# Two transformer layers with latent and grouped attention and routed experts

A Trainium2 kernel in Tile, and a series of changes to it. Each change is traced through the code, then its result is given.

The kernel keeps the activations of 512 tokens in `xs` and runs two layers of attention, gated output projection and a 16-expert mixture with two experts per token. `Stream.load` loads weights by DMA and splits each into a high and a low part, so that `mm3` builds a product from three matmuls accumulated in PSUM. For the experts, `table` turns routing into row numbers and gate weights per slot, `gather` fetches token rows from `frows`, and `scatter` puts results into `yrows`. The unrolled loop over `e` handles the first `C` slots of each expert, while `fallback()` handles three further blocks in a conditional that holds a runtime loop. Tile orders the engines from tile accesses, and each tag's slot count bounds how many of its tiles live at once.

## The inputs

The reference program's inputs, by name, type and shape:

~~~text
x: float32 [1, 256, 1024]
c: float32 [1, 1024]
ctx: float32 [1, 256, 1024]
c_ctx: float32 [1024]
w_mod: float32 [2, 1024, 6144]
b_mod: float32 [2, 6144]
g_attn: float32 [2, 1024]
g_ffn: float32 [2, 1024]
w_in: float32 [2, 1024, 3232]
g_cq: float32 [2, 256]
w_uq: float32 [2, 256, 768]
g_ckv: float32 [2, 128]
w_ukv: float32 [2, 128, 1024]
g_qa: float32 [2, 96]
g_ka: float32 [2, 96]
g_qb: float32 [2, 64]
g_kb: float32 [2, 64]
w_oa: float32 [2, 512, 1024]
w_ob: float32 [2, 512, 1024]
w_out: float32 [2, 1024, 1024]
w_router: float32 [1024, 16]
b_router: float32 [16]
w_e_gate: float32 [2, 16, 1024, 512]
w_e_up: float32 [2, 16, 1024, 512]
w_e_down: float32 [2, 16, 512, 1024]
w_s_gate: float32 [2, 1024, 512]
w_s_up: float32 [2, 1024, 512]
w_s_down: float32 [2, 512, 1024]
~~~

## The kernel

This version passes the check below. Parts that the changes do not touch are left out, as marked.

~~~python
import math
from contextlib import ExitStack
import numpy as np
import concourse.bass as bass
import concourse.tile as tile
from concourse import mybir
from concourse.masks import make_identity
F32 = mybir.dt.float32
F32R = mybir.dt.float32r
I32 = mybir.dt.int32
AF = mybir.ActivationFunctionType
ALU = mybir.AluOpType
AX = mybir.AxisListType
PSUM = bass.MemoryType.PSUM
P = 128
D = 1024
KC = D // P
SEQ = 256
CTXN = 256
DEPTH = 2
GRID_W = 64
NH = 8
NOPE = 64
ROPE = 32
QK = NOPE + ROPE
HD = 64
KVL = 128
NE = 16
NG = 4
EPG = NE // NG
FF = 512
EPS = 1e-6
SCALE_A = QK ** -0.5
SCALE_B = HD ** -0.5
SLOTS = (128, 64)
AHEAD = 3
FB_AT = 4
NOROW = 4096
CH = 2048
class Stream:
    def __init__(self, tc, raw, parts=(), size=CH):
        self.nc, self.size = tc.nc, size
        self.rp = [p for p, n in raw for _ in range(n)]
        self.sp = [p for p, n in parts for _ in range(n)]
        self.nr = self.ns = 0
    def raw(self, src, kc, n):
        v = self.rp[self.nr % len(self.rp)].tile([P, CH], F32, tag="raw", name="raw")[:, :kc * n]
        self.nr += 1
        v = v.rearrange("p (k n) -> p k n", k=kc)
        self.nc.sync.dma_start(out=v, in_=src.rearrange("(k p) n -> p k n", p=P))
        return v
    def parts(self, n):
        hp, lp = self.sp[self.ns % len(self.sp)]
        self.ns += 1
        return (hp.tile([P, self.size], F32R, tag="hi", name="hi")[:, :n],
                lp.tile([P, self.size], F32R, tag="lo", name="lo")[:, :n])
    def load(self, src, kc, n):
        nc = self.nc
        v = self.raw(src, kc, n)
        st = min(kc, self.size // n)
        out = []
        for k0 in range(0, kc, st):
            h, lo = (a.rearrange("p (k n) -> p k n", k=st) for a in self.parts(st * n))
            nc.scalar.copy(out=h, in_=v[:, k0:k0 + st])
            nc.vector.tensor_tensor(out=lo, in0=v[:, k0:k0 + st], in1=h.bitcast(F32), op=ALU.subtract)
            out += [(h[:, k], lo[:, k]) for k in range(st)]
        return out
def build(tc, I, out, dbg=None):
    nc = tc.nc
    es = ExitStack()
    def pool(st, name, bufs=1, **kw):
        if kw.get("space") is None:
            kw["reuse_waits"] = "tile"
        return st.enter_context(tc.tile_pool(name=name, bufs=bufs, **kw))
# ... lines 75 to 81 left out
    TT = nc.vector.tensor_tensor
    TS = nc.vector.tensor_scalar
    GT = nc.gpsimd.tensor_tensor
    ACT = nc.scalar.activation
    def mm_bank(name="mm"):
        turn[0] = (turn[0] + 1) % 5
        return (ps if turn[0] in (1, 3) else pq).tile([P, 512], F32, tag="mm", name=name)
    def m2_bank(name="mm"):
        return ps.tile([P, 512], F32, tag="mm", name=name)
    def sc_bank(name="sc"):
        return pq.tile([P, 512], F32, tag="mm", name=name)
    def tr_bank(name="tr"):
        return pt.tile([P, 512], F32, tag="tr", name=name)
    def f(ap):
        return ap.bitcast(F32)
    def ct(shape, name, dt=F32):
        return cp.tile([P] + list(shape), dt, name=name)
# ... lines 99 to 124 left out
    xs = pool(es, "xs", side="right").tile([P, 4, D], F32, name="xs")
    for t in range(4):
        src = I["ctx"][0] if t < 2 else I["x"][0]
        nc.scalar.dma_start(out=xs[:, t], in_=src[(t % 2) * P:(t % 2) * P + P])
    i_es = ExitStack()
    ip = pool(i_es, "init", side="right")
    rows = ip.tile([P, P], F32, name="rows")
# ... lines 132 to 145 left out
    def gcol(l, k0, n):
        return cols[:, k0 + l * n:k0 + (l + 1) * n]
    TL = (512, 256)
    frows = [dp.tile([TL[l], D], F32, name=f"frows{l}") for l in range(DEPTH)]
    yrows = [dp.tile([2 * TL[l], D], F32, name=f"yrows{l}") for l in range(DEPTH)]
    NBLK = [TL[l] // SLOTS[l] for l in range(DEPTH)]
    tabd = [dp.tile([NBLK[l] - 1, NE * SLOTS[l] // P, P, 3], I32, name=f"tabd{l}") for l in range(DEPTH)]
    sgd = [dp.tile([16, P, TL[l]], F32, name=f"sgd{l}") for l in range(DEPTH)]
    sp = pool(es, "small", 2)
    rawp = (pool(es, "raw", 4), 4)
    def part_pools(st, name, n):
        return ((pool(st, "hi" + name, n), pool(st, "lo" + name, n)), n)
    xst = {}
    def mm3(o, ah, al, bh, bl, start, stop):
        nc.tensor.matmul(o, ah, bh, start=start, stop=False)
        nc.tensor.matmul(o, ah, bl, start=False, stop=False)
        nc.tensor.matmul(o, al, bh, start=False, stop=stop)
    def split(h, lo, src):
        nc.scalar.copy(out=h, in_=src)
        TT(out=lo, in0=src, in1=f(h), op=ALU.subtract)
    def rstd_of(dst, ss, n):
        TS(out=dst, in0=ss, scalar1=1.0 / n, scalar2=EPS, op0=ALU.mult, op1=ALU.add)
        GT(out=dst, in0=dst, in1=neghalf[:, :ss.shape[-1]], op=ALU.pow)
    modA, modB = {}, {}
    modsb = ct([2, 256], "modsb")
# ... lines 171 to 180 left out
    mrow = [dp.tile([4, 2, D], F32, name=f"mrow{l}") for l in range(DEPTH)]
    def put_row(l, v, src, ss):
        for s in ss:
            nc.gpsimd.dma_start(out=mrow[l][v, s].rearrange("(j f) -> j f", j=4),
                                in_=src.rearrange("(j r) f -> j r f", j=4)[:, 2 * l + s])
    def get_row(dst, l, v, s):
        nc.sync.dma_start(out=dst, in_=mrow[l][v, s:s + 1].to_broadcast([P, D]))
    def mod_piece(stm, l, i):
        box = []
        def step(k2):
            if k2 == 0:
                box.append(pm.tile([P, 256], F32, tag="md", name="md"))
                if i >= 2:
                    b = sp.tile([P, 256], F32, tag="mb", name="mb", bufs=1)
                    box.append(b)
                    nc.gpsimd.memset(b, 0.0)
                    for s in range(2):
                        nc.sync.dma_start(out=b.rearrange("(j r) f -> j r f", j=4)[:, 2 * l + s],
                                          in_=I["b_mod"][l].rearrange("(i j f) -> i j f", i=6, j=4)[i])
            w = stm.raw(I["w_mod"][l][2 * k2 * P:2 * (k2 + 1) * P, D * i:D * (i + 1)], 2, D)
            for kk in range(2):
                k = 2 * k2 + kk
                for j in range(4):
                    nc.tensor.matmul(box[0][32 * j:32 * j + 32, :], cs32[:, l, k, :], w[:, kk, 256 * j:256 * j + 256],
                                     start=k == 0, stop=k == KC - 1, tile_position=(0, 32 * j))
            if k2 == KC // 2 - 1:
                dst = modsb[:, i] if i < 2 else box[1]
                TT(out=dst, in0=box[0], in1=dst, op=ALU.add)
                if i == 4:
                    a2 = sp.tile([P, 256], F32, tag="a2", name="a2", bufs=1)
                    nc.vector.scalar_tensor_tensor(out=a2, in0=dst, scalar=1.0, in1=gfr,
                                                   op0=ALU.add, op1=ALU.mult)
                if i >= 2:
                    put_row(l, {2: 0, 4: 1, 3: 2, 5: 3}[i], a2 if i == 4 else dst, (0,) if l == DEPTH - 1 else (0, 1))
        return [lambda k2=k2: step(k2) for k2 in range(KC // 2)]
    def mod_cols(l):
        A = ct([2, KC], f"modA{l}")
        B = ct([2, KC], f"modB{l}")
# ... lines 219 to 230 left out
    def stream_of(t):
        return 1 if t < 2 else 0
    rst = ct([4, 2], "rst")
    def row_stat(t, jk):
        for c in range(2):
            ACT(jk, xs[:, t, 512 * c:512 * c + 512], AF.Square, accum_out=rst[:, t, c:c + 1])
        TT(out=rst[:, t, 0:1], in0=rst[:, t, 0:1], in1=rst[:, t, 1:2], op=ALU.add)
        rstd_of(rst[:, t, 0:1], rst[:, t, 0:1], D)
    def layer(l):
        last = l == DEPTH - 1
        NTQ = 2 if last else 4
        Q0 = 4 - NTQ
        T = NTQ * P
        qc = Q0 * P
        strs = (0,) if last else (0, 1)
        les = ExitStack()
        low = pool(les, f"low{l}")
        gq = low.tile([P, 2 * QK + 2 * HD], F32, name=f"gq{l}")
# ... lines 249 to 254 left out
        def h_tile(name, shape=(512,), dt=F32):
            n = int(np.prod(shape))
            t = hc.tile([P, 512], dt, tag="H", name=name, bufs=20)[:, :n]
            if len(shape) == 1:
                return t
            names = "abcd"[:len(shape)]
            return t.rearrange(f"p ({' '.join(names)}) -> p {' '.join(names)}", **dict(zip(names, shape)))
        def c_tile(name, dt=F32):
            return hc.tile([P, 512], dt, tag="C", name=name, bufs=6)
        def hs(shape, name):
            return hc.tile([P] + list(shape), F32, name=f"{name}{l}")
        a_es = ExitStack()
        sA = pool(a_es, f"S{l}")
        stA = Stream(tc, [rawp], [part_pools(a_es, f"A{l}", 5)], CH // 2)
        if l == 0:
            i_es.close()
            for t in range(4):
                row_stat(t, c_tile("jk"))
            for i in (0, 1):
                for st in mod_piece(stA, 0, i):
                    st()
        hh = sA.tile([P, KC, 512], F32R, name="hh")
        hl = sA.tile([P, KC, 512], F32R, name="hl")
        xn = {}
        for t in range(4):
            for c in range(2):
                xn[t, c] = h_tile(f"xn{t}{c}")
                TS(out=xn[t, c], in0=xs[:, t, 512 * c:512 * c + 512], scalar1=rst[:, t, 0:1], scalar2=None,
                   op0=ALU.mult)
        mod_cols(l)
        for t in range(4):
            s_ = stream_of(t)
            for c in range(2):
                tb = tr_bank()
                for k in range(4):
                    nc.tensor.transpose(tb[:, k * P:(k + 1) * P], xn[t, c][:, k * P:(k + 1) * P], ident)
                hr = c_tile("hr")
                for k in range(4):
                    kk = 4 * c + k
                    A_, B_ = modA[l][:, s_, kk:kk + 1], modB[l][:, s_, kk:kk + 1]
                    if k % 2 == 0:
                        ACT(hr[:, k * P:(k + 1) * P], tb[:, k * P:(k + 1) * P], AF.Identity, bias=B_, scale=A_)
                    else:
                        TS(out=hr[:, k * P:(k + 1) * P], in0=tb[:, k * P:(k + 1) * P], scalar1=A_, scalar2=B_,
                           op0=ALU.mult, op1=ALU.add)
                split(hh[:, 4 * c:4 * c + 4, t * P:(t + 1) * P], hl[:, 4 * c:4 * c + 4, t * P:(t + 1) * P],
                      hr.rearrange("p (k q) -> p k q", k=4))
        def proj(c0, n, tiles, evac):
            ws = [w for k0 in (0, 4) for w in stA.load(I["w_in"][l][k0 * P:(k0 + 4) * P, c0:c0 + n], 4, n)]
            for t in tiles:
                pb = mm_bank()
                for k in range(KC):
                    mm3(pb[:, :n], hh[:, k, t * P:(t + 1) * P], hl[:, k, t * P:(t + 1) * P],
                        *ws[k], k == 0, k == KC - 1)
                evac(t, pb[:, :n])
        ss1 = hs([8], "ss1")
        r1 = hs([8], "r1")
        kr = hs([4, ROPE], "kr")
        tok1 = [h_tile(f"tok1{t}") for t in range(4)]
        kvb = [h_tile(f"kvb{i}", (2, 256)) for i in range(2)]
        qb = {}
        def headnorm(src, dst):
            a, d = src.shape[1:]
            sq = hc.tile([P, 512], F32, tag="sq", name="sq", bufs=1)[:, :a * d].rearrange("p (a d) -> p a d", a=a)
            GT(out=sq, in0=src, in1=src, op=ALU.mult)
            nc.vector.tensor_reduce(out=dst, in_=sq, axis=AX.X, op=ALU.add)
        def rope_apply(x, tabc, tabs):
            nh, w = x.shape[1:]
            hw = w // 4
            m = hc.tile([P, 512], F32, tag="rp", name="rp", bufs=1)[:, :nh * w].rearrange("p (h w) -> p h w", h=nh)
            m2 = hc.tile([P, 512], F32, tag="rp2", name="rp2", bufs=1)[:, :nh * w].rearrange("p (h w) -> p h w", h=nh)
# ... lines 326 to 333 left out
        def fold(g, off, w, name):
            hw = w // 4
            c = hs([2, w], name + "c")
            s = hs([2, w], name + "s")
            GT(out=c, in0=rope[:, :, off:off + w], in1=g.unsqueeze(1).to_broadcast([P, 2, w]), op=ALU.mult)
            for a in range(2):
                for b in range(2):
                    d0 = a * 2 * hw + b * hw
                    s0 = a * 2 * hw + (1 - b) * hw
                    GT(out=s[:, :, d0:d0 + hw], in0=rope[:, :, off + w + d0:off + w + d0 + hw],
                       in1=g[:, s0:s0 + hw].unsqueeze(1).to_broadcast([P, 2, hw]), op=ALU.mult)
            return c, s
# ... lines 346 to 348 left out
        tkb = fold(gkb, 64, HD, "tkb")
        gkk = hs([QK], "gkk")
        nc.vector.tensor_copy(gkk, gka)
        TT(out=gkk[:, :NOPE], in0=gka[:, :NOPE], in1=gqa[:, :NOPE], op=ALU.mult)
        def flat(ap):
            return ap.rearrange("p a b -> p (a b)")
        def ev1(t, pb):
            nc.scalar.copy(out=tok1[t][:, 0:384], in_=pb[:, 0:384])
            nc.vector.tensor_copy(kr[:, t], pb[:, 384:416])
            jk = c_tile("jk")
            ACT(jk[:, :256], pb[:, 0:256], AF.Square, accum_out=ss1[:, t:t + 1])
            ACT(jk[:, 256:384], pb[:, 256:384], AF.Square, accum_out=ss1[:, 4 + t:5 + t])
        gssk, grk = hs([4, 2], "gssk"), hs([4, 2], "grk")
        gssq, grq, gnq = hs([4, 8], "gssq"), hs([4, 8], "grq"), hs([4, 8], "gnq")
        def ev3(t, pb):
            i, u = divmod(t, 2)
            nc.scalar.copy(out=kvb[i][:, u], in_=pb)
            headnorm(kvb[i][:, u, 0:128].rearrange("p (h d) -> p h d", h=2), gssk[:, t])
        def k_prep():
            rstd_of(flat(grk), flat(gssk), HD)
            for t in range(4):
                k3 = kvb[t // 2][:, t % 2, 0:128].rearrange("p (h d) -> p h d", h=2)
                TT(out=k3, in0=k3, in1=grk[:, t].unsqueeze(2).to_broadcast([P, 2, HD]), op=ALU.mult)
                if t < 2:
                    GT(out=k3, in0=k3, in1=gkb.unsqueeze(1).to_broadcast([P, 2, HD]), op=ALU.mult)
                else:
                    rope_apply(k3, tkb[0][:, t - 2], tkb[1][:, t - 2])
            kts = []
            for g in range(2):
                tb = tr_bank()
                for t in range(4):
                    kd = hc.tile([P, 2, HD], F32, tag="kd", name="kd", bufs=2)
# ... lines 381 to 388 left out
        def ev2(t, pb):
            qb[t] = h_tile(f"qb{t}", (8, HD))
            nc.scalar.copy(out=qb[t], in_=pb.rearrange("p (h d) -> p h d", h=8))
            headnorm(qb[t], gssq[:, t])
            rstd_of(grq[:, t], gssq[:, t], HD)
            TS(out=gnq[:, t], in0=grq[:, t], scalar1=-SCALE_B, scalar2=None, op0=ALU.mult)
            TS(out=grq[:, t], in0=grq[:, t], scalar1=SCALE_B, scalar2=None, op0=ALU.mult)
            if t < 2:
                GT(out=qb[t], in0=qb[t], in1=gqb.unsqueeze(1).to_broadcast([P, 8, HD]), op=ALU.mult)
            else:
                rope_apply(qb[t], tqb[0][:, t - 2], tqb[1][:, t - 2])
        proj(0, 416, range(4), ev1)
# ... lines 401 to 411 left out
        for j in range(3):
            tb = tr_bank()
            for t in range(4):
                nc.tensor.transpose(tb[:, t * P:(t + 1) * P], tok1[t][:, j * P:(j + 1) * P], ident)
            cT.append(c_tile(f"cT{j}", F32R))
            cTl.append(c_tile(f"cTl{j}", F32R))
            split(cT[j], cTl[j], tb)
        proj(928, 256, range(4), ev3)
        kts = k_prep()
        proj(416, 512, range(Q0, 4), ev2)
        def wgain(src, kc, n, g, name):
            v = stA.raw(src, kc, n)
            h, lo = (a.rearrange("p (k n) -> p k n", k=kc) for a in wtiles(name, kc * n))
            for k in range(kc):
                ACT(h[:, k], v[:, k], AF.Copy, scale=g[:, k:k + 1])
                nc.vector.scalar_tensor_tensor(out=lo[:, k], in0=v[:, k], scalar=g[:, k:k + 1], in1=f(h[:, k]),
                                               op0=ALU.mult, op1=ALU.subtract)
            return h, lo
        def mla_prep(q):
# ... lines 431 to 433 left out
            ssk = sp.tile([P, 2, 4], F32, tag="ssk", name="ssk")
            ssq = sp.tile([P, 2, 4], F32, tag="ssq", name="ssq")
            rk = sp.tile([P, 2, 4], F32, tag="rk", name="rk")
            rq = sp.tile([P, 2, 4], F32, tag="rq", name="rq")
            nq = sp.tile([P, 2, 4], F32, tag="nq", name="nq")
# ... lines 439 to 454 left out
            for i in range(2):
                kf = ka[i].rearrange("p a b d -> p (a b) d")
                TT(out=kf, in0=kf, in1=rk[:, i].unsqueeze(2).to_broadcast([P, 4, QK]), op=ALU.mult)
                w = QK if i == 0 else NOPE
                GT(out=kf[:, :, 0:w], in0=kf[:, :, 0:w], in1=gkk[:, 0:w].unsqueeze(1).to_broadcast([P, 4, w]),
                   op=ALU.mult)
            for u in range(2):
                rope_apply(ka[1][:, u, :, NOPE:], tka[0][:, u], tka[1][:, u])
            for i in range(Q0 // 2, 2):
# ... lines 464 to 474 left out
                TS(out=rq[:, i], in0=rq[:, i], scalar1=SCALE_A, scalar2=None, op0=ALU.mult)
            if not last:
                qf = qa[0].rearrange("p a b d -> p (a b) d")[:, :, NOPE:]
                GT(out=qf, in0=qf, in1=gqa[:, NOPE:].unsqueeze(1).to_broadcast([P, 4, ROPE]), op=ALU.mult)
# ... lines 479 to 481 left out
        def wtiles(name, n):
            return stA.parts(n)
        quarter = {q: mla_prep(q) for q in range(2)}
        for i4 in range(4):
            c0 = 1184 + i4 * 512
            ws = [w for k0 in (0, 4) for w in stA.load(I["w_in"][l][k0 * P:(k0 + 4) * P, c0:c0 + 512], 4, 512)]
            for j in range(4):
# ... lines 489 to 493 left out
                g = sA.tile([P, T], F32, tag="gst", name="gst", bufs=2)
# ... lines 495 to 499 left out
        oh = [op.tile([P, T], F32R, name=f"oh{i}") for i in range(8)]
        ol = [op.tile([P, T], F32R, name=f"ol{i}") for i in range(8)]
# ... lines 502 to 504 left out
        def wtiles(name, n):
            return [bp.tile([P, n], F32R, tag=name + c, name=name + c, bufs=1) for c in "hl"]
        def tiny(name, n=1):
            return sp.tile([P, n], F32, tag=name, name=name, bufs=4)
        def evac(i, o, src):
            (nc.scalar.copy if i % 2 == 0 else nc.vector.tensor_copy)(out=o, in_=src)
        def mla_pair(qa, ka, vv, rq, nq):
            kt, qt = [], []
            for h in range(2):
                for dst, src, t0, tag in ((kt, ka, 0, "kt"), (qt, qa, Q0, "qt")):
# ... lines 515 to 518 left out
                    dst.append(bp.tile([P, 512], F32, tag=tag, name=tag, bufs=4))
                    evac(h + len(qt), dst[h][:QK, :n], tb[:QK, :n])
            def qmm(j, pb, t, nkeys):
                c = (t - Q0) * P
                nc.tensor.matmul(pb, qt[j][:QK, c:c + P], kt[j][:QK, :nkeys], start=True, stop=True)
            def sel(a):
                a = a.rearrange("p i (u h) -> p (i u) h", u=2)
                return lambda j, t, n: a[:, t:t + n, j]
            return qmm, sel(rq), sel(nq), lambda j, t: vv[:, t, j]
        def gqa_pair(p_):
# ... lines 529 to 533 left out
            for j, (a, b) in enumerate(((0, 64), (64, 0))):
                q = bp.tile([P, 512], F32R, tag="qt", name="qs", bufs=4)
# ... lines 536 to 539 left out
            def qmm(j, pb, t, nkeys):
                c = (t - Q0) * P
                nc.tensor.matmul(pb, qs[j][:, c:c + P], kh[:, :nkeys], start=True, stop=False)
                nc.tensor.matmul(pb, qs[j][:, c:c + P], kl[:, :nkeys], start=False, stop=True)
            def sel(a):
                return lambda j, t, n: a[:, t:t + n, 2 * p_ + j]
            return (qmm, sel(grq), sel(gnq),
                    lambda j, t: kvb[t // 2][:, t % 2, 128 + 64 * g:192 + 64 * g])
        def probs(pair, t, n, nkeys):
            qmm, sc, nsc, vst = pair
            out_ = []
            for j in range(2):
# ... lines 552 to 558 left out
                pr = bp.tile([P, n, nkeys], F32, tag="pr", name="pr", bufs=8)
# ... lines 560 to 565 left out
        def values(pair, t, n, nkeys, prs, d):
# ... lines 567 to 569 left out
            for j in range(2):
# ... lines 571 to 575 left out
                pts.append(bp.tile([P, 512], F32, tag="pt", name="pt", bufs=4))
# ... lines 577 to 587 left out
        for pl, i in ([(0, 2), (0, 3), (0, 4), (0, 5), (1, 0), (1, 1)] if l == 0 else [(1, 2), (1, 3), (1, 4), (1, 5)]):
            fill += mod_piece(stB, pl, i)
        steps = [(i, *w) for i in order for w in [(2, 1, 512), (3, 1, 512)] + ([] if last else [(0, 2, 256)])]
        pairs, prq = {}, []
        nf = np_ = 0
        for n, (i, *w) in enumerate(steps):
            if i in prep_at and steps[n - 1][0] != i:
                quarter[prep_at[i]] = mla_prep(prep_at[i])
            while np_ < min(len(steps), n + AHEAD + 1):
                ip = steps[np_][0]
                if ip not in pairs:
                    pairs[ip] = gqa_pair(ip) if ip < 4 else mla_pair(*quarter[ip - 4])
                prq.append(probs(pairs[ip], *steps[np_][1:]))
                np_ += 1
# ... lines 602 to 608 left out
        les.close()
        if dbg is not None and dbg[0] == f"oT{l}":
            for i in range(8):
                nc.sync.dma_start(out=dbg[1][i * P:(i + 1) * P, :T], in_=f(oh[i]))
        w_es = ExitStack()
        wpool = part_pools(w_es, f"W{l}", 6)
        c_es = ExitStack()
        stC = Stream(tc, [rawp], [wpool] + ([part_pools(c_es, f"C{l}", 4)] if last else []), CH // 2)
        yp = pool(c_es, f"y{l}")
        yhl = [[yp.tile([P, T], F32R, name=f"y{p_}{i}") for i in range(8)] for p_ in "hl"]
        gt1 = {s: yp.tile([P, D], F32, name=f"gt1{s}") for s in strs}
# ... lines 620 to 624 left out
        for cg in range(2):
            wo = [stC.load(I[nm][l][:, cg * 512:(cg + 1) * 512], 4, 512) for nm in ("w_oa", "w_ob")]
            for j in range(4):
                i = cg * 4 + j
                sg = []
                for br in range(2):
                    s = mp.tile([P, T], F32, tag="sg", name="sg", bufs=4)
# ... lines 632 to 646 left out
        def bcast(name, v, s, p_):
            t = p_.tile([P, D], F32, name=f"{name}{s}")
            get_row(t, l, v, s)
            return t
        A2 = {s: bcast("A2", 1, s, ab) for s in strs}
        B2 = {s: bcast("B2", 2, s, ab) for s in strs}
        for blk in range(2):
            ws = [w for k0 in (0, 4) for w in stC.load(I["w_out"][l][k0 * P:(k0 + 4) * P, blk * 512:(blk + 1) * 512], 4, 512)]
            for t in range(Q0, 4):
                pb = mm_bank()
# ... lines 657 to 659 left out
                tmp = yp.tile([P, 512], F32, tag="rtmp", name="rtmp", bufs=2)
                TT(out=tmp, in0=pb, in1=gt1[stream_of(t)][:, blk * 512:(blk + 1) * 512], op=ALU.mult)
                xv = xs[:, t, blk * 512:(blk + 1) * 512]
                (TT if t == 3 and blk else GT)(out=xv, in0=xv, in1=tmp, op=ALU.add)
        c_es.close()
        if dbg is not None and dbg[0] == f"xa{l}":
            for t in range(Q0, 4):
                nc.sync.dma_start(out=dbg[1][(t - Q0) * P:(t - Q0 + 1) * P, :], in_=xs[:, t])
        NT = NTQ
        raw2 = [(pool(w_es, f"raw2{l}", 4), 4)] if last else []
        stD = Stream(tc, [rawp] + raw2, [wpool], CH // 2)
        f_es = ExitStack()
        rt = pool(f_es, f"rt{l}")
        fT = pool(f_es, f"fT{l}")
        fl = fT.tile([P, KC, T], F32R, name=f"fl{l}")
        fh = fT.tile([P, KC, T], F32R, name=f"fh{l}")
        def small(shape, name, dt=F32):
            return rt.tile([P] + list(shape), dt, name=name)
# ... lines 678 to 681 left out
        with ExitStack() as x_es:
            xp = pool(x_es, f"fx{l}", side="right")
            ss = xp.tile([P, 4], F32, name="ss")
            r = xp.tile([P, 4], F32, name="r")
            for t in range(NT):
                s_ = stream_of(t + Q0)
                fr = xp.tile([P, D], F32, name=f"fr{t}")
                ACT(fr, xs[:, t + Q0], AF.Square, accum_out=ss[:, t:t + 1])
                rstd_of(r[:, t:t + 1], ss[:, t:t + 1], D)
                nc.vector.scalar_tensor_tensor(out=fr, in0=xs[:, t + Q0], scalar=r[:, t:t + 1], in1=A2[s_],
                                               op0=ALU.mult, op1=ALU.mult)
                (TT if t == NT - 1 else GT)(out=fr, in0=fr, in1=B2[s_], op=ALU.add)
                nc.gpsimd.dma_start(out=frows[l][t * P:(t + 1) * P], in_=fr)
                for c in range(2):
# ... lines 696 to 705 left out
        sh = shp.tile([P, 4, T], F32R, name="shh")
        sl = shp.tile([P, 4, T], F32R, name="shl")
        gt2 = fp_.tile([P, len(strs), D], F32, name="gt2")
# ... lines 709 to 738 left out
        def first_max(src, n, name):
            mx = small([NT], name + "m")
            oh_ = small([NT, n], name + "o")
            ix = small([NT], name + "i")
            nc.vector.tensor_reduce(out=mx, in_=src, axis=AX.X, op=ALU.max)
            TT(out=oh_, in0=src, in1=mx.unsqueeze(2).to_broadcast([P, NT, n]), op=ALU.is_equal)
            TS(out=oh_, in0=oh_, scalar1=-100.0, scalar2=100.0, op0=ALU.mult, op1=ALU.add)
            TT(out=oh_, in0=oh_, in1=iota_e[:, :n].unsqueeze(1).to_broadcast([P, NT, n]), op=ALU.add)
            nc.vector.tensor_reduce(out=ix, in_=oh_, axis=AX.X, op=ALU.min)
            TT(out=oh_, in0=oh_, in1=ix.unsqueeze(2).to_broadcast([P, NT, n]), op=ALU.is_equal)
            return oh_
# ... lines 750 to 754 left out
        A = [first_max(msk, NE, "f1")]
# ... lines 756 to 759 left out
        M = small([NT + 1, NE], "M")
# ... lines 761 to 772 left out
        wgt = small([2, NT], "wgt")
        for r_ in range(2):
            TT(out=tmp, in0=A[r_], in1=sc, op=ALU.mult)
            nc.vector.tensor_reduce(out=wgt[:, r_], in_=tmp, axis=AX.X, op=ALU.add)
        ws_ = small([NT], "ws")
        TT(out=ws_, in0=wgt[:, 0], in1=wgt[:, 1], op=ALU.add)
# ... lines 779 to 782 left out
        cnti = fp_.tile([P, 1], I32, name="cnti")
        nc.vector.tensor_copy(cnti, cnt)
        C = SLOTS[l]
        G = P // C
        NR = NE // G
        slot = fp_.tile([P, 2, NT], F32, name="slot")
        odd = fp_.tile([P, 2, NT], F32, name="odd")
        mov = fp_.tile([P, 2, NT, NR, 3], F32, name="mov")
        pay = small([2, NT, 3], "pay")
        for r_ in range(2):
            for t in range(NT):
                for c, x in ((0, t * P - NOROW), (2, t * P + r_ * T - NOROW)):
                    nc.gpsimd.tensor_scalar(out=pay[:, r_, t, c:c + 1], in0=iota_p, scalar1=float(x), scalar2=None,
                                            op0=ALU.add)
        nc.vector.tensor_copy(pay[:, :, :, 1], wgt)
        for r_ in range(2):
            TT(out=tmp, in0=A[r_], in1=pos[:, :NT], op=ALU.mult)
            nc.vector.tensor_reduce(out=slot[:, r_], in_=tmp, axis=AX.X, op=ALU.add)
            hot = A[r_]
            if G == 2:
                TT(out=tmp, in0=A[r_], in1=half.unsqueeze(1).to_broadcast([P, NT, NE]), op=ALU.mult)
                nc.vector.tensor_reduce(out=odd[:, r_], in_=tmp, axis=AX.X, op=ALU.add)
                hot = small([NT, NR], f"hot{r_}")
                a2 = A[r_].rearrange("p t (r g) -> p t r g", g=2)
                TT(out=hot, in0=a2[:, :, :, 0], in1=a2[:, :, :, 1], op=ALU.add)
            TT(out=mov[:, r_], in0=hot.unsqueeze(3).to_broadcast([P, NT, NR, 3]),
               in1=pay[:, r_].unsqueeze(2).to_broadcast([P, NT, NR, 3]), op=ALU.mult)
        def table(blk, tp):
            col = tp.tile([P, 2, NT], F32, tag="col", name="col")
            TS(out=col, in0=slot, scalar1=float(-C * blk), scalar2=None, op0=ALU.add)
            if G == 2:
                for op_, x in ((ALU.is_ge, float(C)), (ALU.is_lt, 0.0)):
                    if op_ == ALU.is_ge or blk:
                        bad = tp.tile([P, 2, NT], F32, tag="bad", name="bad")
                        TS(out=bad, in0=col, scalar1=x, scalar2=1024.0, op0=op_, op1=ALU.mult)
                        TT(out=col, in0=col, in1=bad, op=ALU.add)
                TT(out=col, in0=col, in1=odd, op=ALU.add)
            pb = mm_bank("tab")[:, :NR * 3]
            ohs = []
            for i in range(2 * NT):
                r_, t = divmod(i, NT)
                ohs.append(tp.tile([P, P], F32, tag="oh", name="oh", bufs=2 * NT))
                TS(out=ohs[i], in0=iota_r, scalar1=col[:, r_, t:t + 1], scalar2=None, op0=ALU.is_equal)
            for i in range(2 * NT):
                r_, t = divmod(i, NT)
                nc.tensor.matmul(pb, ohs[i], mov[:, r_, t].rearrange("p r c -> p (r c)"), start=i == 0, stop=i == 2 * NT - 1)
            tb_ = tp.tile([P, NR, 3], I32, tag="tab" if blk == 0 else "tab2", name="tab", bufs=1 if blk == 0 else 2)
            v = pb.rearrange("p (r c) -> p r c", c=3)
            for c in (0, 2):
                rows_ = tp.tile([P, NR], F32, tag="rows", name="rows")
                TS(out=rows_, in0=v[:, :, c], scalar1=float(NOROW), scalar2=None, op0=ALU.add)
                nc.vector.tensor_copy(tb_[:, :, c], rows_)
            nc.vector.tensor_copy(f(tb_)[:, :, 1], v[:, :, 1])
            return tb_
        tabp = pool(mes, f"tab{l}", 2, side="right")
        for _ in range(2):
            nc.gpsimd.memset(tabp.tile([P, D], F32, tag="xg", name="xg"), 0.0)
        tab = table(0, tabp)
        with ExitStack() as x_es:
            xp = pool(x_es, f"shx{l}")
            sil = [xp.tile([P, T], F32, name=f"sil{j}") for j in range(4)]
            for wi, nm in enumerate(("w_s_gate", "w_s_up")):
                ws = [w for k0 in (0, 4) for w in stD.load(I[nm][l][k0 * P:(k0 + 4) * P, :], 4, 512)]
                for j in range(4):
# ... lines 847 to 851 left out
                    if wi == 0:
                        ACT(sil[j], pb[:, :T], AF.Silu)
                    else:
                        TT(out=sil[j], in0=sil[j], in1=pb[:, :T], op=ALU.mult)
                        split(sh[:, j], sl[:, j], sil[j])
        f_es.close()
        e_es = ExitStack()
        ep = pool(e_es, f"exp{l}", 2)
        stE = Stream(tc, [rawp] + raw2, [wpool] + ([] if last else [part_pools(e_es, f"E{l}", 2)]), CH // 2)
        yprev = []
        if G == 2:
            pad = [ep.tile([P, 4, P], F32R, name=f"pad{c}", bufs=1) for c in "hl"]
            for p_ in pad:
                nc.gpsimd.memset(f(p_), 0.0)
        def shared_down(blk):
            ws = stE.load(I["w_s_down"][l][:, blk * 512:(blk + 1) * 512], 4, 512)
            for t in range(NT):
                pb = m2_bank()
                for k in range(4):
                    mm3(pb, sh[:, k, t * P:(t + 1) * P], sl[:, k, t * P:(t + 1) * P], *ws[k], k == 0, k == 3)
                tm = ep.tile([P, 512], F32, tag="hs", name="tm")
                TT(out=tm, in0=pb, in1=gt2[:, stream_of(t + Q0), blk * 512:(blk + 1) * 512], op=ALU.mult)
                xv = xs[:, t + Q0, blk * 512:(blk + 1) * 512]
                GT(out=xv, in0=xv, in1=tm, op=ALU.add)
        def gather(idx):
            x_ = tabp.tile([P, D], F32, tag="xg", name="xg")
            nc.gpsimd.indirect_dma_start(out=x_[:, :], out_offset=None, in_=frows[l][:, :],
                                         in_offset=bass.IndirectOffsetOnAxis(ap=idx, axis=0),
                                         bounds_check=T - 1, oob_is_err=False)
            xt = ep.tile([P, G, KC, 2, C], F32R, tag="xt", name="xt")
            for half_ in range(2):
                tb = tr_bank()
                for k in range(4):
                    kk = half_ * 4 + k
                    nc.tensor.transpose(tb[:, k * P:(k + 1) * P], x_[:, kk * P:(kk + 1) * P], ident)
                v = tb.rearrange("p (k g s) -> p g k s", k=4, g=G)
                for g in range(G):
                    split(xt[:, g, half_ * 4:half_ * 4 + 4, 0], xt[:, g, half_ * 4:half_ * 4 + 4, 1], v[:, g])
            return xt
        def first(xt, g, src):
            ws = [w for k0 in (0, 4) for w in stE.load(src(k0), 4, 512)]
            pb = sc_bank("pgu")
            for k in range(KC):
                if G == 1:
                    mm3(pb, xt[:, 0, k, 0], xt[:, 0, k, 1], *ws[k], k == 0, k == KC - 1)
                else:
                    x2 = xt[:, g, k].rearrange("p a s -> p (a s)")
                    for i in range(2):
                        nc.tensor.matmul(pb, x2, ws[k][i], start=k == 0 and i == 0, stop=k == KC - 1 and i == 1)
            return pb
        def folded(a, o):
            for k in range(4):
                nc.tensor.matmul(o[:, k * 64:k * 64 + 64], a[:, k * P:(k + 1) * P], foldm, start=True, stop=True)
        def gate_act(pg):
            if G == 1:
                h_ = ep.tile([P, 512], F32, tag="hs", name="hs")
                ACT(h_, pg, AF.Silu)
                return h_
            gs = ep.tile([P, 512], F32, tag="hs", name="gs")
            nc.scalar.copy(out=gs, in_=pg)
            tb = tr_bank("ht")
            folded(gs, tb)
            h_ = ep.tile([P, 256], F32, tag="hf", name="hf")
            ACT(h_, tb[:, 0:256], AF.Silu)
            return h_
        def middle(h_, pu, gate_, g=0):
            tb = pm.tile([P, 512], F32, tag="md", name="ht")
            if g == 0:
                hth = ep.tile([P, 4, C], F32R, tag="hth", name="hth")
                htl = ep.tile([P, 4, C], F32R, tag="htl", name="htl")
            else:
                hth, htl = pad
            if G == 1:
                nc.vector.scalar_tensor_tensor(out=h_, in0=pu, scalar=gate_, in1=h_, op0=ALU.mult, op1=ALU.mult)
                for k in range(4):
                    nc.tensor.transpose(tb[:, k * P:(k + 1) * P], h_[:, k * P:(k + 1) * P], ident)
                split(hth, htl, tb.rearrange("p (k s) -> p k s", k=4))
                return hth, htl
            us = ep.tile([P, 512], F32, tag="us", name="us")
            nc.vector.tensor_copy(us, pu)
            folded(us, tb)
            TT(out=h_, in0=h_, in1=tb[:, 0:256], op=ALU.mult)
            split(hth[:, :, g * C:], htl[:, :, g * C:], h_.rearrange("p (k s) -> p k s", k=4))
            return hth, htl
        def second(h, g, src, yo, gate_):
            a, b_ = g * C, g * C + C
            for b in range(2):
                ws = stE.load(src(b), 4, 512)
                pb = m2_bank()
                for k in range(4):
                    wh, wl = ws[k]
                    for i, (x, w) in enumerate(((h[0], wh), (h[0], wl), (h[1], wh))):
                        nc.tensor.matmul(pb[:b_], x[:, k], w, start=k == 0 and i == 0, stop=k == 3 and i == 2)
                o = yo[a:b_, b * 512:(b + 1) * 512]
                if G == 1:
                    nc.scalar.copy(out=o, in_=pb)
                else:
                    ACT(o, pb[a:b_], AF.Copy, scale=gate_[a:b_])
        def scatter(yo, dest):
            i_ = nc.gpsimd.indirect_dma_start(
                out=yrows[l][:, :], out_offset=bass.IndirectOffsetOnAxis(ap=dest, axis=0),
                in_=yo[:, :], in_offset=None, bounds_check=2 * T - 1, oob_is_err=False)
            for p_ in yprev:
                tc.declare_no_dep(i_.ins, p_.ins, reason="every row has one writer")
            yprev.append(i_)
        def yo_tile():
            return ep.tile([P, D], F32, tag="yo", name="yo")
        def src_of(e):
            return [lambda k0: I["w_e_gate"][l, e][k0 * P:(k0 + 4) * P, :],
                    lambda k0: I["w_e_up"][l, e][k0 * P:(k0 + 4) * P, :],
                    lambda b: I["w_e_down"][l, e][:, b * 512:(b + 1) * 512]]
# ... lines 963 to 965 left out
        def fallback():
            cv = nc.values_load(cnti[0:1, 0:1], min_val=0, max_val=T)
            with tc.If(cv > C):
                nb = NBLK[l] - 1
                for b in range(nb):
                    nc.sync.dma_start(out=tabd[l][b].rearrange("r p c -> p r c"), in_=table(b + 1, tabp))
                with tc.For_i(0, NR, 1) as e:
                    tv = tabd[l].rearrange("b r p c -> r b p c")
                    tb2 = ep.tile([P, nb, 3], I32, tag="tb2", name="tb2", bufs=1)
                    for b in range(nb):
                        nc.sync.dma_start(out=tb2[:, b], in_=tv[bass.ds(e, 1), b].rearrange("o p c -> (o p) c"))
                    def dyn(nm, g):
                        return I[nm][l].rearrange("(r g) k n -> g r k n", g=G)[g][bass.ds(e, 1)]
                    one = lambda ap: ap.rearrange("o k n -> (o k) n")
                    for b in range(nb):
                        yprev.clear()
                        X = gather(tb2[:, b, 0:1])
                        yo = yo_tile()
                        gate_ = f(tb2)[:, b, 1:2]
                        for g in range(G):
                            hg = gate_act(first(X, g, lambda k0: one(dyn("w_e_gate", g)[:, k0 * P:(k0 + 4) * P, :])))
                            pu = first(X, g, lambda k0: one(dyn("w_e_up", g)[:, k0 * P:(k0 + 4) * P, :]))
                            second(middle(hg, pu, gate_, g), g,
                                   lambda b_: one(dyn("w_e_down", g)[:, :, b_ * 512:(b_ + 1) * 512]), yo, gate_)
                        scatter(yo, tb2[:, b, 2:3])
        for e in range(NE):
            r_, g = divmod(e, G)
            if e == FB_AT:
                fallback()
            if e in (0, FB_AT):
                X = gather(tab[:, r_, 0:1])
                hg = gate_act(first(X, g, src_of(e)[0]))
            pu = first(X, g, src_of(e)[1])
            if g == G - 1 and e + 1 not in (FB_AT, NE):
                X = gather(tab[:, r_ + 1, 0:1])
            if g == 0:
                yo = yo_tile()
            gate_ = f(tab)[:, r_, 1:2]
            h = middle(hg, pu, gate_, g)
            if e + 1 not in (FB_AT, NE):
                hg = gate_act(first(X, (e + 1) % G, src_of(e + 1)[0]))
            second(h, g, src_of(e)[2], yo, gate_)
            if g == G - 1 and r_ < NR - 1:
                scatter(yo, tab[:, r_, 2:3])
            if not last and e in (6, 8):
                shared_down((e - 6) // 2)
        rowf = ep.tile([P, NT], F32, tag="rowf", name="rowf", bufs=1)
        for t in range(NT):
            TS(out=rowf[:, t:t + 1], in0=tab[:, NR - 1, 0:1], scalar1=float(-t * P), scalar2=None, op0=ALU.add)
        xt2 = [ep.tile([P, 2, D], F32, tag="xt", name="y1") for _ in range(NT // 2)]
        for t in range(NT):
            y0 = (tabp, ep)[t // 2].tile([P, D], F32, tag=("xg", "yc")[t // 2], name="y0")
            y1 = xt2[t // 2][:, t % 2]
            nc.scalar.dma_start(out=y0, in_=yrows[l][t * P:(t + 1) * P])
            nc.scalar.dma_start(out=y1, in_=yrows[l][T + t * P:T + (t + 1) * P])
# ... lines 1021 to 1026 left out
        for t in range(NT):
            gt = gt2[:, stream_of(t + Q0)]
            xv = xs[:, t + Q0]
            oh_ = tabp.tile([P, P], F32, tag="oh", name="oh", bufs=2 * NT)
            TS(out=oh_, in0=iota_r, scalar1=rowf[:, t:t + 1], scalar2=None, op0=ALU.is_equal)
            for c in range(2):
                pb = mm_bank("yl")
                nc.tensor.matmul(pb, oh_, yo[:, 512 * c:512 * c + 512], start=True, stop=True)
                tm = ep.tile([P, 512], F32, tag="hs", name="tm")
                TT(out=tm, in0=pb, in1=gt[:, 512 * c:512 * c + 512], op=ALU.mult)
                (GT, TT)[c](out=xv[:, 512 * c:512 * c + 512], in0=xv[:, 512 * c:512 * c + 512], in1=tm, op=ALU.add)
            if last:
                nc.sync.dma_start(out=out[0][t * P:(t + 1) * P], in_=xv)
            else:
                row_stat(t, tm)
        e_es.close()
        w_es.close()
        mes.close()
        if dbg is not None and dbg[0] == f"xm{l}":
            for t in range(Q0, 4):
                nc.sync.dma_start(out=dbg[1][(t - Q0) * P:(t - Q0 + 1) * P, :], in_=xs[:, t])
    for l in range(DEPTH):
        layer(l)
        if dbg is not None and dbg[0][-1] == str(l):
            break
    es.close()
def rope_table():
    def ang(pos, half):
        inv = np.float32(10000.0) ** (-np.arange(0, half, 2, dtype=np.float32) / np.float32(half))
        return pos.astype(np.float32)[:, None] * inv[None, :].astype(np.float32)
# ... lines 1057 to 1065 left out
_INS = ['x', 'c', 'ctx', 'c_ctx', 'w_mod', 'b_mod', 'g_attn', 'g_ffn', 'w_in', 'g_cq', 'w_uq', 'g_ckv', 'w_ukv',
        'g_qa', 'g_ka', 'g_qb', 'g_kb', 'w_oa', 'w_ob', 'w_out', 'w_router', 'b_router',
        'w_e_gate', 'w_e_up', 'w_e_down', 'w_s_gate', 'w_s_up', 'w_s_down']
def kernel(**inputs):
# ... lines 1070 to 1073 left out
    for name in _INS + ["rope_tab"]:
        a = rope_table() if name == "rope_tab" else np.ascontiguousarray(inputs[name])
        arrays[f"in_{name}_dram"] = a
        I[name] = nc.dram_tensor(f"in_{name}_dram", a.shape, mybir.dt.from_np(a.dtype), kind="ExternalInput").ap()
    out = nc.dram_tensor("out_0_dram", (1, SEQ, D), F32, kind="ExternalOutput").ap()
# ... lines 1079 to 1083 left out
~~~

## The check

Each version is built for the chip and then run in the instruction-level simulator with its race detector on. The run must end, and the outputs must be finite and agree with the reference within bounds. A version can fail by a data race (a PSUM bank conflict among them), a semaphore race, a deadlock, NaN or inf, wrong values, a read of memory that it has not written, or a refusal by the build. The simulator fills memory that was never written with NaN and refuses most reads of bytes that still belong to an earlier tile. Tile gives a tile its slot at its first write; tiles of one tag take their slots in the order in which the code first writes them, while other ready work may be reordered; a deadlock over slots is found when the kernel is built.

## Change 1, to the kernel above

~~~diff
--- before.py
+++ after.py
@@ -34,7 +34,7 @@
 SCALE_B = HD ** -0.5
 SLOTS = (128, 64)
 AHEAD = 3
-FB_AT = 4
+FB_AT = 0
 NOROW = 4096
 CH = 2048
 class Stream:
@@ -826,7 +826,7 @@
             for i in range(2 * NT):
                 r_, t = divmod(i, NT)
                 nc.tensor.matmul(pb, ohs[i], mov[:, r_, t].rearrange("p r c -> p (r c)"), start=i == 0, stop=i == 2 * NT - 1)
-            tb_ = tp.tile([P, NR, 3], I32, tag="tab" if blk == 0 else "tab2", name="tab", bufs=1 if blk == 0 else 2)
+            tb_ = tp.tile([P, NR, 3], I32, tag="tab", name="tab")
             v = pb.rearrange("p (r c) -> p r c", c=3)
             for c in (0, 2):
                 rows_ = tp.tile([P, NR], F32, tag="rows", name="rows")
@@ -988,15 +988,14 @@
                             second(middle(hg, pu, gate_, g), g,
                                    lambda b_: one(dyn("w_e_down", g)[:, :, b_ * 512:(b_ + 1) * 512]), yo, gate_)
                         scatter(yo, tb2[:, b, 2:3])
+        X = gather(tab[:, 0, 0:1])
+        hg = gate_act(first(X, 0, src_of(0)[0]))
         for e in range(NE):
-            r_, g = divmod(e, G)
             if e == FB_AT:
                 fallback()
-            if e in (0, FB_AT):
-                X = gather(tab[:, r_, 0:1])
-                hg = gate_act(first(X, g, src_of(e)[0]))
+            r_, g = divmod(e, G)
             pu = first(X, g, src_of(e)[1])
-            if g == G - 1 and e + 1 not in (FB_AT, NE):
+            if g == G - 1 and e + 1 < NE:
                 X = gather(tab[:, r_ + 1, 0:1])
             if g == 0:
                 yo = yo_tile()
~~~

The change sets `FB_AT` to 0, issues the first `gather` and `gate_act` ahead of the loop and thus of `fallback()`, and gives all `table` results one tag, `tab`, at the pool's default count. Two things are to be checked: whether `fallback()` can get its `xt` and `hs` slots while `X` and `hg` await later readers, and whether its `table` calls can get `tab` slots while `tab` is still needed.

`X = gather(tab[:, 0, 0:1])` writes an `xt` tile, and in layer 0, where `G` is 1, `gate_act` writes `hg` under `hs`. `ep` gives both of these tags two slots. Their last readers, `pu = first(X, g, src_of(e)[1])` and `middle(hg, pu, gate_, g)`, follow `fallback()`. The body of `tc.If(cv > C)` writes three tiles of each tag, one per `b` with `nb` = 3, and so uses both slots. One is free, so both tags are one slot short.

The body needs `tab` earlier still, because `table(b + 1, tabp)` precedes its gathers. Three tables over two slots use both, while `tab = table(0, tabp)` holds one. An `If` is scheduled as one unit, so both must be free at its start. The held tile is released only after all its readers, including `gather(tab[:, r_ + 1, 0:1])` for rows 1 to 15. Those gathers write `xg` and `xt` tiles, ordered behind the block's own. The block waits for the tile, the tile for the gathers, and the gathers for the block.

Verdict: it deadlocks.

Result: the version deadlocked.

~~~text
DeadlockException: Deadlock detected!
Tile mb_10623 (needed by I-10624, InstMemset from kernel.py::196) is waiting for a slot of tag 'mb' (without tag= or offset=, a tile's tag is its name) of pool 'small' (bufs=1); all of that tag's slots are held by mb_10228.
Tile tab_5058 (needed by I-5030, BassTileConditionalBlock from kernel.py::968) is waiting for a slot of tag 'tab' (without tag= or offset=, a tile's tag is its name) of pool 'tab0' (bufs=2); only 1 of that tag's slots is held (by tab_4667), but this control-flow block can't start until as many are free as its body uses.
If the tiles on a line above must be live at the same time, raise bufs= for their tag or give some of them another tag.
  line 1078, in kernel: with tile.TileContext(nc, schedule_with_timeline_sim=True) as tc:
~~~

## Change 2, to the kernel above

~~~diff
--- before.py
+++ after.py
@@ -1002,7 +1002,7 @@
                 yo = yo_tile()
             gate_ = f(tab)[:, r_, 1:2]
             h = middle(hg, pu, gate_, g)
-            if e + 1 not in (FB_AT, NE):
+            if e + 1 < NE:
                 hg = gate_act(first(X, (e + 1) % G, src_of(e + 1)[0]))
             second(h, g, src_of(e)[2], yo, gate_)
             if g == G - 1 and r_ < NR - 1:
~~~

The change lets the iteration just before `FB_AT` also compute `hg` for the next expert, without altering the `gather` condition or the restart at `FB_AT`. Two things are to be checked: whether the `hg` that `middle` reads at `FB_AT` comes from the `gather` issued after `fallback()`, and whether the additional `first` and `gate_act` leave no `xt` or `hs` slot held across `fallback()`.

At `e` = 3, `if g == G - 1 and e + 1 not in (FB_AT, NE):` is false, so `X` stays the tile of row 3 in layer 0 and of row 1 in layer 1. The added `hg` applies expert 4's gate weights to those rows. At `e` = 4, after `fallback()`, `if e in (0, FB_AT):` rebinds both names: `X = gather(tab[:, r_, 0:1])` with `r_` 4 or 2, then `hg = gate_act(first(X, g, src_of(e)[0]))`. `middle(hg, pu, gate_, g)` reads that new tile, and the earlier `hg` has no reader.

A tile's release depends on its accessors. The old `X` gains only the matmuls of the added `first`, issued before `fallback()`. In layer 0 the added `hs` tile has one access, the `Silu` write. In layer 1 the `hs` tile `gs` is read by `folded`, and the `hf` tile is only written. All these accesses precede the block, so both `xt` and both `hs` slots come free for its body, and the unread values reach no output.

Verdict: it passes the check.

Result: the version passed the check.

## Change 3, to the kernel above

~~~diff
--- before.py
+++ after.py
@@ -826,7 +826,7 @@
             for i in range(2 * NT):
                 r_, t = divmod(i, NT)
                 nc.tensor.matmul(pb, ohs[i], mov[:, r_, t].rearrange("p r c -> p (r c)"), start=i == 0, stop=i == 2 * NT - 1)
-            tb_ = tp.tile([P, NR, 3], I32, tag="tab" if blk == 0 else "tab2", name="tab", bufs=1 if blk == 0 else 2)
+            tb_ = tp.tile([P, NR, 3], I32, tag="tab", name="tab")
             v = pb.rearrange("p (r c) -> p r c", c=3)
             for c in (0, 2):
                 rows_ = tp.tile([P, NR], F32, tag="rows", name="rows")
~~~

The change puts the tables built in `fallback()` under the same tag, `tab`, as the table of block 0, with the pool's two buffers for all of them. Two things are to be checked: whether each `tb_` copied to `tabd` is fully read before its slot is rewritten, and whether three `table` calls in `fallback()` can get slots while `tab` has readers after it.

Each table of the body is the source of `nc.sync.dma_start(out=tabd[l][b].rearrange("r p c -> p r c"), in_=table(b + 1, tabp))`. A tile's release depends on all its accessors, this DMA included, so the third table can take the first one's slot only after that copy is complete. No table is overwritten before it is read.

`tabp` gives the tag two slots, and with `nb` = 3 the body writes three `tab` tiles over them, so it uses both. `tc.If(cv > C)` is scheduled as one unit, with no outside instruction in between, so both slots must be free when it starts. `tab = table(0, tabp)` holds one. In layer 0 its readers after the block include the gathers of rows 4 to 15 and `gate_ = f(tab)[:, r_, 1:2]`, used by `middle`. Those gathers write `xg` and `xt` tiles, which get slots in code order, behind the body's own gathers. So the block needs the slot of block 0's table, that table needs its later gathers, and they need the block: one slot free against two wanted, for good.

Verdict: it deadlocks.

Result: the version deadlocked.

~~~text
DeadlockException: Deadlock detected!
Tile mb_10623 (needed by I-10624, InstMemset from kernel.py::196) is waiting for a slot of tag 'mb' (without tag= or offset=, a tile's tag is its name) of pool 'small' (bufs=1); all of that tag's slots are held by mb_10228.
Tile tab_5684 (needed by I-5656, BassTileConditionalBlock from kernel.py::968) is waiting for a slot of tag 'tab' (without tag= or offset=, a tile's tag is its name) of pool 'tab0' (bufs=2); only 1 of that tag's slots is held (by tab_4667), but this control-flow block can't start until as many are free as its body uses.
If the tiles on a line above must be live at the same time, raise bufs= for their tag or give some of them another tag.
  line 1079, in kernel: with tile.TileContext(nc, schedule_with_timeline_sim=True) as tc:
~~~

## Change 4, on top of change 2

~~~diff
--- before.py
+++ after.py
@@ -34,7 +34,7 @@
 SCALE_B = HD ** -0.5
 SLOTS = (128, 64)
 AHEAD = 3
-FB_AT = 4
+FB_AT = 0
 NOROW = 4096
 CH = 2048
 class Stream:
@@ -268,11 +268,11 @@
         stA = Stream(tc, [rawp], [part_pools(a_es, f"A{l}", 5)], CH // 2)
         if l == 0:
             i_es.close()
-            for t in range(4):
-                row_stat(t, c_tile("jk"))
             for i in (0, 1):
                 for st in mod_piece(stA, 0, i):
                     st()
+        ss = hs([4, 2], "ss")
+        r = hs([4], "r")
         hh = sA.tile([P, KC, 512], F32R, name="hh")
         hl = sA.tile([P, KC, 512], F32R, name="hl")
         xn = {}
@@ -826,7 +826,7 @@
             for i in range(2 * NT):
                 r_, t = divmod(i, NT)
                 nc.tensor.matmul(pb, ohs[i], mov[:, r_, t].rearrange("p r c -> p (r c)"), start=i == 0, stop=i == 2 * NT - 1)
-            tb_ = tp.tile([P, NR, 3], I32, tag="tab" if blk == 0 else "tab2", name="tab", bufs=1 if blk == 0 else 2)
+            tb_ = tp.tile([P, NR, 3], I32, tag="tab", name="tab")
             v = pb.rearrange("p (r c) -> p r c", c=3)
             for c in (0, 2):
                 rows_ = tp.tile([P, NR], F32, tag="rows", name="rows")
@@ -988,15 +988,14 @@
                             second(middle(hg, pu, gate_, g), g,
                                    lambda b_: one(dyn("w_e_down", g)[:, :, b_ * 512:(b_ + 1) * 512]), yo, gate_)
                         scatter(yo, tb2[:, b, 2:3])
+        X = gather(tab[:, 0, 0:1])
+        hg = gate_act(first(X, 0, src_of(0)[0]))
         for e in range(NE):
-            r_, g = divmod(e, G)
             if e == FB_AT:
                 fallback()
-            if e in (0, FB_AT):
-                X = gather(tab[:, r_, 0:1])
-                hg = gate_act(first(X, g, src_of(e)[0]))
+            r_, g = divmod(e, G)
             pu = first(X, g, src_of(e)[1])
-            if g == G - 1 and e + 1 not in (FB_AT, NE):
+            if g == G - 1 and e + 1 < NE:
                 X = gather(tab[:, r_ + 1, 0:1])
             if g == 0:
                 yo = yo_tile()
~~~

The change drops layer 0's initial `row_stat` calls, adds tiles `ss` and `r`, sets `FB_AT` to 0, moves the first `gather` and `gate_act` ahead of `fallback()`, and merges the table tags. Two things are to be checked: whether `rst` is written before layer 0's `xn` reads it, and whether `fallback()` can get its slots while `tab`, `X` and `hg` have readers after it.

Layer 0's `xn` lines read `rst[:, t, 0:1]` as `scalar1`. The calls `row_stat(t, c_tile("jk"))`, which wrote `rst` ahead of them, are gone; the other printed call, `row_stat(t, tm)`, stands at the end of the layer. `ss` and `r` do not stand in for `rst`. Layer 0 would scale by unwritten bytes, which the simulator would meet in a run, whereas a circle over slots already stops the build.

The body of `tc.If(cv > C)` writes three tables under `tab`, which has two slots, and uses both. As one scheduling unit it needs both free at its start, and `tab = table(0, tabp)` holds one. That tile waits for later readers such as `gather(tab[:, r_ + 1, 0:1])`, whose `xg` and `xt` tiles follow the body's own in code order. Block, tile and gathers wait for each other. `X` and, in layer 0, `hg` likewise hold one of two `xt` and `hs` slots, but the body writes its tables before its gathers, so `tab` is met first.

Verdict: it deadlocks.

Result: the version deadlocked.

~~~text
DeadlockException: Deadlock detected!
Tile mb_10603 (needed by I-10604, InstMemset from kernel.py::196) is waiting for a slot of tag 'mb' (without tag= or offset=, a tile's tag is its name) of pool 'small' (bufs=1); all of that tag's slots are held by mb_10208.
Tile tab_5036 (needed by I-5008, BassTileConditionalBlock from kernel.py::968) is waiting for a slot of tag 'tab' (without tag= or offset=, a tile's tag is its name) of pool 'tab0' (bufs=2); only 1 of that tag's slots is held (by tab_4645), but this control-flow block can't start until as many are free as its body uses.
If the tiles on a line above must be live at the same time, raise bufs= for their tag or give some of them another tag.
  line 1078, in kernel: with tile.TileContext(nc, schedule_with_timeline_sim=True) as tc:
~~~

## Change 5, to the kernel above

~~~diff
--- before.py
+++ after.py
@@ -34,7 +34,7 @@
 SCALE_B = HD ** -0.5
 SLOTS = (128, 64)
 AHEAD = 3
-FB_AT = 4
+FB_AT = 0
 NOROW = 4096
 CH = 2048
 class Stream:
~~~

The change sets `FB_AT` to 0, so that `fallback()` is issued before the first expert instead of before the fifth. Two things are to be checked: whether no `X` or `hg` tile written before `fallback()` is read after it, with every later expert still getting its `gather`, and whether the scatters that `yprev` exempts from ordering against `fallback()`'s last one write disjoint rows of `yrows`.

At `e` = 0 `fallback()` comes first, and `if e in (0, FB_AT):` then makes `X` and `hg`; no gather precedes the block, so it finds both `xt` and both `hs` slots free. Block 0's table keeps the single `tab` slot, while the body uses `tab2`. `e + 1 not in (FB_AT, NE)` now excludes only `e` = 15, so gathers reach rows 1 to 15 in layer 0 and 1 to 7 in layer 1, and `hg` is made for experts 1 to 15.

`yprev.clear()` runs per `b`, so block 3's scatter remains in `yprev` and `declare_no_dep` takes away every later scatter's direct dependency on it. The Trainium skill, "DMA: Bandwidth & Descriptors", says a shared queue does not order them either. A destination is `p + t * P + r_ * T`, distinct per token and rank, and `col`, the slot minus `C * blk`, with `bad` added in layer 1 to whatever falls outside the block, matches within one block only. Block 0 and block 3 thus name different rows. Empty slots hold 4096, beyond `2 * T - 1`, and are dropped, so no row has two writers.

Verdict: it passes the check.

Result: the version passed the check.
